# A change to a kernel

A Trainium2 kernel in raw Bass. Each change is traced through the code before it is run; then its result is given, and at the end why.

## The inputs

From the reference program:

~~~python
D_MODEL = 1024
BATCH = 1
SEQ = 256
DEPTH = 2
HEAD_DIM = 64
NORM_EPS = 1e-6
A_HEADS = 8
A_WIDTH = A_HEADS * HEAD_DIM
A_PATTERNS = ((128, 1), (512, 4), (2048, 16))
A_ROT_DIMS = HEAD_DIM // 4
A_ROPE_THETA = 500000.0
B_Q_HEADS = 8
B_KV_HEADS = 2
B_Q_WIDTH = B_Q_HEADS * HEAD_DIM
B_KV_WIDTH = B_KV_HEADS * HEAD_DIM
B_ROPE_THETA = 10000.0
GRID_W = 64
Q_BLOCK = 128
IN_SPLITS = (A_WIDTH, A_WIDTH, A_WIDTH, B_Q_WIDTH, B_KV_WIDTH, B_KV_WIDTH, D_MODEL, D_MODEL)
IN_COLS = sum(IN_SPLITS)
IN_OFFSETS = tuple(int(v) for v in np.cumsum(IN_SPLITS)[:-1])
N_EXPERTS = 32
N_GROUPS = 4
EXPERTS_PER_GROUP = N_EXPERTS // N_GROUPS
TOP_K = 2
D_FF_EXPERT = D_MODEL // 2
MOE_BLOCK = 256
kernel_name = "hybrid_dilated_gqa_grouped_moe_block"
_drawn_inputs = setup_inputs
def setup_inputs(seed: int = 0) -> dict:
    key = jax.random.key(seed)
    ks = jax.random.split(key, 18)
    def nrm(k, shape, scale):
        return jax.random.normal(k, shape, jnp.float32) * scale
    return {
        "x": nrm(ks[0], (BATCH, SEQ, D_MODEL), 1.0),
        "c": nrm(ks[1], (BATCH, D_MODEL), 1.0),
        "w_ada": nrm(ks[2], (DEPTH, D_MODEL, 6 * D_MODEL), 0.5 * D_MODEL ** -0.5),
        "b_ada": nrm(ks[3], (DEPTH, 6 * D_MODEL), 0.02),
        "g_mix": 1.0 + nrm(ks[4], (DEPTH, D_MODEL), 0.02),
        "w_in": nrm(ks[5], (DEPTH, D_MODEL, IN_COLS), D_MODEL ** -0.5),
        "qn_a": 1.0 + nrm(ks[6], (DEPTH, HEAD_DIM), 0.02),
        "kn_a": 1.0 + nrm(ks[7], (DEPTH, HEAD_DIM), 0.02),
        "qn_b": 1.0 + nrm(ks[8], (DEPTH, HEAD_DIM), 0.02),
        "kn_b": 1.0 + nrm(ks[9], (DEPTH, HEAD_DIM), 0.02),
        "w_pa": nrm(ks[10], (DEPTH, A_WIDTH, D_MODEL), A_WIDTH ** -0.5),
        "w_pb": nrm(ks[11], (DEPTH, B_Q_WIDTH, D_MODEL), B_Q_WIDTH ** -0.5),
        "w_out": nrm(ks[12], (DEPTH, D_MODEL, D_MODEL), D_MODEL ** -0.5),
        "g_ffn": 1.0 + nrm(ks[13], (DEPTH, D_MODEL), 0.02),
        "w_router": nrm(ks[14], (D_MODEL, N_EXPERTS), D_MODEL ** -0.5),
        "w_gate": nrm(ks[15], (DEPTH, N_EXPERTS, D_MODEL, D_FF_EXPERT), D_MODEL ** -0.5),
        "w_up": nrm(ks[16], (DEPTH, N_EXPERTS, D_MODEL, D_FF_EXPERT), D_MODEL ** -0.5),
        "w_down": nrm(ks[17], (DEPTH, N_EXPERTS, D_FF_EXPERT, D_MODEL), D_FF_EXPERT ** -0.5),
    }
def setup_inputs(seed=0):
    import zlib
    import numpy as np
    out = dict(_drawn_inputs(seed))
    spreads = {}
    factors = {'g_mix': 5.549, 'qn_a': 8.0, 'kn_a': 5.848, 'qn_b': 8.0, 'kn_b': 5.854}
    for name, (base, spread) in spreads.items():
        noise = np.random.default_rng([zlib.crc32(name.encode()), seed]).standard_normal(out[name].shape)
        drawn = base * np.exp(spread * noise) if base else spread * noise
        out[name] = jnp.asarray(drawn.astype(out[name].dtype))
    for name, factor in factors.items():
        out[name] = (out[name] * factor).astype(out[name].dtype)
    return out
~~~

## The kernel

This version passes the check below. Parts that the changes do not touch are left out, as marked.

~~~python
from contextlib import ExitStack
import numpy as np
import concourse.bass as bass
from concourse import mybir
ALU = mybir.AluOpType
ACT = mybir.ActivationFunctionType
AX = mybir.AxisListType
F32 = mybir.dt.float32
I32 = mybir.dt.int32
P = 128
D = 1024
T = 256
DEPTH = 2
DC = D // P
TT = T // P
E = 64
HA = 8
KVB = 2
NH = 2 * HA
AW = HA * E
IN_COLS = 3 * AW + AW + 2 * KVB * E + 2 * D
NE = 32
NG = 4
EG = NE // NG
FF = D // 2
FC = FF // P
W = 64
NBLK = T // W
SLOTS = 2 * T
SPAD = SLOTS + W
EPS = 1e-6
QSCALE = E ** -0.5
MASKED = -1e37
RSQRT_MAGIC = 1597463007.0
RING = 6
RW = 4096
C_ID, C_ONE, C_UP, C_MASK = 0, 128, 256, 384
C_COSA, C_SINA = 896, 928
C_COSB, C_SINB = 960, 1088
C_IOTA, C_DESC = 1216, 1728
NCONST = 1736
def constants():
    k = np.zeros((P, NCONST), np.float32)
    k[:, C_ID:C_ID + P] = np.eye(P)
    k[:, C_ONE:C_ONE + P] = 1.0
    k[:, C_UP:C_UP + P] = np.triu(np.ones((P, P)), 1)
    t = np.arange(T)
    gap = np.abs(t[:, None] - t[None, :])
    count = (gap <= 64).astype(int) + (gap % 4 == 0) + (gap % 16 == 0)
    mask = np.where(count > 0, np.log(np.maximum(count, 1)) / QSCALE, MASKED)
    def rotary(pos, half, theta):
        freq = np.float32(theta) ** (-np.arange(half, dtype=np.float32) / np.float32(half))
        ang = (pos.astype(np.float32)[:, None] * freq.astype(np.float32)).astype(np.float32).astype(np.float64)
        cos, sin = np.cos(ang), np.sin(ang)
        return np.concatenate([cos, cos], 1), np.concatenate([-sin, sin], 1)
    ca, sa = rotary(t, 8, 500000.0)
    cr, sr = rotary(t // 64, 16, 10000.0)
    cc, sc = rotary(t % 64, 16, 10000.0)
    cb, sb = np.concatenate([cr, cc], 1), np.concatenate([sr, sc], 1)
    for n in range(TT):
        rows = slice(n * P, (n + 1) * P)
        k[:, C_MASK + n * T:C_MASK + (n + 1) * T] = mask[rows]
        k[:, C_COSA + n * 16:C_COSA + (n + 1) * 16] = ca[rows]
        k[:, C_SINA + n * 16:C_SINA + (n + 1) * 16] = sa[rows]
        k[:, C_COSB + n * E:C_COSB + (n + 1) * E] = cb[rows]
        k[:, C_SINB + n * E:C_SINB + (n + 1) * E] = sb[rows]
    k[:, C_IOTA:C_IOTA + SLOTS] = np.arange(SLOTS)
    k[:, C_DESC:C_DESC + EG] = EG - np.arange(EG)
    return k
ADA = [(l, j, kh) for l in range(DEPTH) for j in range(6) for kh in range(2)]
BATCH = [(0, 4), (4, 12), (12, 24)]
Z_KINDS = ["qa", "ka", "kb", "qb", "va"]
ZN = [(k, t) for k in Z_KINDS for t in range(TT)]
QN = [(k, t) for k in ("qa", "ka", "kb", "qb") for t in range(TT)]
Z_COLS = {"qa": (0, 512), "ka": (512, 512), "va": (1024, 512), "qb": (1536, 512), "kb": (2048, 256)}
GATE_COL = IN_COLS - 2 * D
def filler(l, h):
    q, r = divmod(h, 4)
    if l == 0:
        a = 4 + 5 * q
        return [[("gate", 4 * q), ("gate", 4 * q + 1)],
                [("gate", 4 * q + 2), ("gate", 4 * q + 3), ("ada", a)],
                [("ada", a + 1), ("ada", a + 2)],
                [("ada", a + 3), ("ada", a + 4)]][r]
    return [("gate", h)]
def weight_items():
    items = [("ada", n) for n in range(4)]
    for l in range(DEPTH):
        items += [("z", l, k) for k in Z_KINDS]
        for h in range(NH):
            for f in filler(l, h):
                if f[0] == "ada":
                    items.append(f)
                elif f[1] % 4 == 0:
                    items.append(("gate", l, f[1] // 4))
        items += [("pa", l), ("pb", l), ("out", l, 0), ("out", l, 1)]
        items += [(w, l, e) for e in range(NE) for w in ("wg", "wu", "wd")]
    return items
def psum_groups():
    g = [("XT", q) for q in range(4)]
    for l in range(DEPTH):
        g += [("MS", l, 0), ("RB", l, 0)]
        for n, k in enumerate(Z_KINDS):
            g += [("Z", l, k, t) for t in range(TT)]
            if n:
                g += [("QT", l, Z_KINDS[n - 1], t) for t in range(TT)]
        for h in range(NH + 1):
            if h < NH:
                g.append(("S", l, h))
            if h >= 1:
                g.append(("PT", l, h - 1))
            if h < NH:
                for f in filler(l, h):
                    if f[0] == "gate" and f[1] % 2 == 0:
                        g.append(("G", l, f[1] // 2))
            if h >= 1:
                if (h - 1) % 4 == 0:
                    g.append(("O", l, (h - 1) // 4))
                if (h - 1) % 4 == 3:
                    g.append(("YT", l, (h - 1) // 4))
        for n in ("PA", "PB", "OUT"):
            g += [(n, l, q) for q in range(4)]
        g += [("MS", l, 1), ("RB", l, 1)]
        g += [("RT", l)] + [("H2", l, q) for q in range(4)]
        g += [("CNT", l), ("START", l), ("POS", l)]
        g += [("XS", l, c) for c in range(DC)] + [("WT", l, q) for q in range(2)]
        g += [("MOE", l)]
        g += [("YS", l, q) for q in range(8)] + [("CMB", l, q) for q in range(4)]
    g += [("FIN", q) for q in range(4)]
    return g
NBANK = 7
def plan_banks():
    place, before, owner, full = {}, {}, [None] * NBANK, [0] * NBANK
    n = 0
    for g in psum_groups():
        if g[0] == "MOE":
            before[g] = [o for o in owner[:6] if o is not None]
            for b in range(6):
                owner[b] = g
            n = 0
            continue
        if g[0] == "O":
            b = NBANK - 1
        else:
            b = n % (NBANK - 1)
            n += 1
        before[g] = [owner[b]] if owner[b] is not None else []
        full[b] += 1
        place[g] = (b, full[b])
        owner[b] = g
    return place, before
def build(nc, x, c, w_ada, b_ada, g_mix, w_in, qn_a, kn_a, qn_b, kn_b, w_pa, w_pb, w_out, g_ffn,
          w_router, w_gate, w_up, w_down, const, out, overflow_at=W):
    place, before = plan_banks()
    items = weight_items()
    index = {it: n for n, it in enumerate(items)}
    ctx = ExitStack()
    with ctx:
        def sb(name, shape, dt=F32):
            return ctx.enter_context(nc.sbuf_tensor(name, shape, dt))
        def sem(name):
            return ctx.enter_context(nc.semaphore(name))
        ring = sb("ring", [P, RING, RW])
        xT = sb("xT", [P, DC, T])
        hT = sb("hT", [P, DC, T])
        con = sb("con", [P, NCONST])
        g_sb = sb("g_sb", [P, 2, DEPTH, DC])
        qk_gain = sb("qk_gain", [P, 4, DEPTH, E])
        b_sb = sb("b_sb", [P, DEPTH, 6, DC])
        wr_sb = sb("wr_sb", [P, DC, NE])
        c_sb = sb("c_sb", [P, DC])
        cond = sb("cond", [P, DC])
        mod = sb("mod", [P, DEPTH, 6, DC])
        mscale = sb("mscale", [P, DEPTH, 2, DC])
        ghalf = sb("ghalf", [P, DEPTH, DC])
        nw = sb("nw", [P, 4, 8])
        rstd = sb("rstd", [P, 8])
        diag = sb("diag", [P, TT, P])
        ccol = sb("ccol", [NE, P])
        tables = [sb(f"table{l}", [1, NBLK * NE + 1], I32) for l in range(DEPTH)]
        mx = sb("mx", [P, 2, TT])
        nmax = sb("nmax", [P, 2, TT])
        den = sb("den", [P, 2, TT, 4])
        rden = sb("rden", [P, 2, TT, 4])
        WORK = 20224
        work = sb("work", [P, WORK])
        at = [0]
        def part(n):
            a = work[:, at[0]:at[0] + n]
            at[0] += n
            assert at[0] <= WORK
            return a
        va = part(TT * AW).rearrange("p (t n) -> p t n", t=TT)
        vb = part(TT * KVB * E).rearrange("p (t n) -> p t n", t=TT)
        qT = {"qa": part(4 * T).rearrange("p (c t) -> p c t", c=4),
              "ka": part(4 * T).rearrange("p (c t) -> p c t", c=4),
              "qb": part(4 * T).rearrange("p (c t) -> p c t", c=4),
              "kb": part(2 * T).rearrange("p (c t) -> p c t", c=2)}
        zsq = part(2 * AW).rearrange("p (b n) -> p b n", b=2)
        zraw = part(2 * AW).rearrange("p (b n) -> p b n", b=2)
        zq = part(2 * AW).rearrange("p (b n) -> p b n", b=2)
        ztmp = part(2 * AW).rearrange("p (b n) -> p b n", b=2)
        gth = part(2 * DC * T).rearrange("p (b c t) -> p b c t", b=2, c=DC)
        ybr = part(2 * TT * AW).rearrange("p (b t n) -> p b t n", b=2, t=TT)
        yT = part(2 * 4 * T).rearrange("p (b c t) -> p b c t", b=2, c=4)
        sm = part(2 * TT * T).rearrange("p (b t n) -> p b t n", b=2, t=TT)
        pr = part(2 * TT * T).rearrange("p (b t n) -> p b t n", b=2, t=TT)
        pT = part(2 * TT * T).rearrange("p (b t n) -> p b t n", b=2, t=TT)
        at[0] = 0
        xs = part(DC * SPAD).rearrange("p (c s) -> p c s", c=DC)
        ys = part(DC * SPAD).rearrange("p (c s) -> p c s", c=DC)
        sel_s = part(TT * SLOTS).rearrange("p (t s) -> p t s", t=TT)
        sel_w = part(TT * SLOTS).rearrange("p (t s) -> p t s", t=TT)
        sel_t = part(TT * SLOTS).rearrange("p (t s) -> p t s", t=TT)
        h2 = part(TT * D).rearrange("p (t c n) -> p t c n", t=TT, c=DC)
        wT = part(4 * T).rearrange("p (s t) -> p s t", s=4)
        xblk = part(2 * DC * W).rearrange("p (b c s) -> p b c s", b=2, c=DC)
        th = part(2 * FC * W).rearrange("p (b f s) -> p b f s", b=2, f=FC)
        sw = part(2 * FC * W).rearrange("p (b f s) -> p b f s", b=2, f=FC)
        hb = part(2 * FC * W).rearrange("p (b f s) -> p b f s", b=2, f=FC)
        rt = part(24 * TT * NE).rearrange("p (r n) -> p r n", r=24)
        yd = work[:, 0:4 * D].rearrange("p (s d) -> p s d", s=4)
        xin = work[:, 0:TT * D].rearrange("p (t d) -> p t d", t=TT)
        fin = work[:, 4096:4096 + TT * D].rearrange("p (t n c) -> p t n c", t=TT, c=DC)
        ident = con[:, C_ID:C_ID + P]
        ones = con[:, C_ONE:C_ONE + P]
        upper = con[:, C_UP:C_UP + P]
        iota = con[:, C_IOTA:C_IOTA + SLOTS]
        desc = con[:, C_DESC:C_DESC + EG]
        bank = [ctx.enter_context(nc.psum_tensor(f"bank{b}", [P, 512], F32)) for b in range(8)]
        ada_ps = bank[7]
        def ps(g):
            return bank[place[g][0]]
        landed = [sem(f"weights_landed{s}") for s in range(RING)]
        full = [sem(f"bank_full{b}") for b in range(NBANK)]
        s_in = [sem(f"input_landed{n}") for n in range(14)]
        s_xT = sem("xT_chunk_ready")
        s_cexp = sem("cond_tanh")
        s_cond = sem("cond_ready")
        s_ada = sem("ada_item_used")
        s_mod = sem("mod_ready")
        s_sq = sem("squares_ready")
        s_ms = sem("mean_square_taken")
        s_diag = sem("rstd_diag_ready")
        s_hn = sem("h_normed")
        s_h = sem("h_ready")
        s_z = sem("z_copied")
        s_zq = sem("qk_roped")
        s_qT = sem("qkT_ready")
        s_smx = sem("scores_masked")
        s_nm = sem("neg_max_ready")
        s_exp = sem("probs_ready")
        s_pv = sem("values_done")
        s_pT = sem("probsT_ready")
        s_y = sem("branch_quad_ready")
        s_yT = sem("branchT_quad_ready")
        s_g = sem("gate_tanh_ready")
        s_ma = sem("branch_a_gated")
        s_mb = sem("branch_b_gated")
        s_m = sem("merged_ready")
        s_out0 = sem("w_out_first_half_used")
        s_x1 = sem("x_after_mixer")
        s_rmax = sem("router_max_ready")
        s_rexp = sem("router_exp_ready")
        s_sel = sem("selection_ready")
        s_cnt = sem("counts_copied")
        s_start = sem("starts_copied")
        s_tab = sem("table_ready")
        s_slot = sem("slots_taken")
        s_S = sem("gather_matrix_ready")
        s_Wm = sem("combine_matrix_ready")
        s_h2 = sem("h_token_major_ready")
        s_pad = sem("xs_pad_cleared")
        s_xsa = sem("xs_even_ready")
        s_xsv = sem("xs_odd_ready")
        s_wT = sem("combineT_ready")
        s_xb = sem("expert_tokens_ready")
        s_gd = sem("expert_gate_done")
        s_ud = sem("expert_up_done")
        s_yd = sem("expert_down_done")
        s_th = sem("expert_tanh_ready")
        s_sw = sem("expert_swish_ready")
        s_hb = sem("expert_hidden_ready")
        s_ys = sem("expert_result_stored")
        s_yea = sem("results_even_copied")
        s_yev = sem("results_odd_copied")
        s_x2 = sem("x_after_experts")
        s_fin = sem("output_ready")
        s_out = sem("output_stored")
        s_link = sem("dve_step")
        fb = [{n: sem(f"over{l}_{n}") for n in ("landed", "x", "up", "down", "tanh", "swish", "h", "ys")}
              for l in range(DEPTH)]
        XC = [s_xsa, s_xsv]
        def released(g):
            k, r = g[0], g[1:]
            if k == "XT":
                return [(s_xT, r[0] + 1)]
            if k == "FIN":
                return [(s_fin, r[0] + 1)]
            l = r[0]
            if k == "MS":
                return [(s_ms, 2 * l + r[1] + 1)]
            if k == "RB":
                return [(s_hn, 2 * l + r[1] + 1)]
            if k == "Z":
                return [(s_z, 10 * l + ZN.index(r[1:]) + 1)]
            if k == "QT":
                return [(s_qT, 8 * l + QN.index(r[1:]) + 1)]
            if k == "S":
                return [(s_exp, NH * l + r[1] + 1)]
            if k == "PT":
                return [(s_pT, NH * l + r[1] + 1)]
            if k == "G":
                return [(s_g, 8 * l + r[1] + 1)]
            if k == "O":
                return [(s_y, 4 * l + r[1] + 1)]
            if k == "YT":
                return [(s_yT, 4 * l + r[1] + 1)]
            if k == "PA":
                return [(s_ma, 4 * l + r[1] + 1)]
            if k == "PB":
                return [(s_mb, 4 * l + r[1] + 1)]
            if k == "OUT":
                return [(s_x1, 8 * l + 2 * r[1] + 2)]
            if k == "RT":
                return [(s_rexp, l + 1)]
            if k == "H2":
                return [(s_h2, 4 * l + r[1] + 1)]
            if k == "CNT":
                return [(s_cnt, l + 1)]
            if k == "START":
                return [(s_tab, l + 1)]
            if k == "POS":
                return [(s_slot, l + 1)]
            if k == "XS":
                return [(XC[r[1] % 2], 4 * l + r[1] // 2 + 1)]
            if k == "WT":
                return [(s_wT, 2 * l + r[1] + 1)]
            if k == "MOE":
                return [(s_hb, NE * (l + 1)), (s_ys, NE * (l + 1))]
            if k == "YS":
                return [((s_yea, s_yev)[r[1] % 2], 4 * l + r[1] // 2 + 1)]
            assert k == "CMB"
            return [(s_x2, 8 * l + 2 * r[1] + 2)]
        def bank_wait(pe, g):
            for o in before[g]:
                for s, v in released(o):
                    pe.wait_ge(s, v)
        def full_wait(eng, g):
            b, v = place[g]
            eng.wait_ge(full[b], v)
        def full_inc(ins, g):
            ins.then_inc(full[place[g][0]], 1)
# ... lines 354 to 366 left out
        def slot_of(it):
            return index[it] % RING
        def weights_wait(eng, it):
            n = index[it]
            eng.wait_ge(landed[n % RING], 16 * (n // RING + 1))
        def rows_8p(w):
            return w.rearrange("(p c) n -> p c n", p=P)
        def rows_128c(w):
            return w.rearrange("(c p) n -> p c n", p=P)
        def expert_src(k, l, e):
            w = {"wg": w_gate, "wu": w_up, "wd": w_down}[k][l]
            w = w[e] if isinstance(e, int) else w[bass.ds(e, 1)].rearrange("a r n -> (a r) n")
            return rows_128c(w) if k == "wd" else rows_8p(w)
# ... lines 380 to 405 left out
        small = [
            (xin[:, :, :], x[0].rearrange("(t p) d -> p t d", p=P)),
            (con[:, :], const),
            (c_sb[:, :], c[0].rearrange("(p c) -> p c", p=P)),
            (b_sb[:, :, :, :], b_ada.rearrange("l (j p c) -> p l j c", j=6, p=P)),
# ... lines 411 to 415 left out
            (qk_gain[:, 3], kn_b.partition_broadcast(P)),
            (wr_sb[:, :, :], w_router.rearrange("(p c) e -> p c e", p=P)),
        ]
        IN_X, IN_CON, IN_C, IN_B, IN_G, IN_QK, IN_WR = 0, 1, 2, 3, 4, 6, 10
        block = ctx.enter_context(nc.Block())
        @block.sync
        def _(sp):
            def stream(n):
                if n >= RING:
                    sp.wait_ge(*used(items[n - RING]))
                load(sp, items[n])
            n = 0
            for l in range(DEPTH):
# ... lines 429 to 440 left out
                sp.wait_ge(s_tab, l + 1)
                count = sp.value_load(tables[l][0:1, NBLK * NE:NBLK * NE + 1], min_val=0, max_val=T)
                with sp.If(count > overflow_at):
                    f = fb[l]
                    sp.wait_ge(s_yd, NE * (l + 1))
                    with sp.Fori(0, NE) as e:
                        sp.wait_ge(f["down"], e * NBLK)
                        for j, k in enumerate(("wg", "wu", "wd")):
                            sp.dma_start(ring[:, j, :].rearrange("p (c n) -> p c n", c=4 if k == "wd" else DC),
                                         expert_src(k, l, e)).then_inc(f["landed"], 16)
                    sp.wait_ge(f["down"], NE * NBLK)
            sp.wait_ge(s_out, 16)
        @block.gpsimd
        def _(pool):
            for n, (dst, src) in enumerate(small):
                pool.dma_start(dst, src).then_inc(s_in[n], 16)
            for l in range(DEPTH):
# ... lines 458 to 463 left out
                def tokens(e, j, steady):
                    if steady:
                        pool.wait_ge(s_ud, e + (NE * l - 1))
                    first = pool.value_load(tables[l][0:1, bass.ds(e, 1)] if steady else tables[l][0:1, e:e + 1],
                                            min_val=0, max_val=SLOTS)
                    pool.tensor_copy(xblk[:, j], xs[:, :, bass.ds(first, W)]).then_inc(s_xb, 1)
                for j in range(2):
                    tokens(j, j, False)
                with pool.Fori(1, NE // 2) as i:
                    for j in range(2):
                        tokens(i * 2 + j, j, True)
                count = pool.value_load(tables[l][0:1, NBLK * NE:NBLK * NE + 1], min_val=0, max_val=T)
                with pool.If(count > overflow_at):
                    f = fb[l]
                    pool.wait_ge(s_ud, NE * (l + 1))
                    with pool.Fori(0, NE) as e:
                        for b in range(NBLK):
                            pool.wait_ge(f["up"], e * NBLK + b)
                            first = pool.value_load(tables[l][0:1, bass.ds(e + b * NE, 1)], min_val=0, max_val=SLOTS)
                            pool.tensor_copy(xblk[:, 0], xs[:, :, bass.ds(first, W)]).then_inc(f["x"], 1)
        @block.scalar
        def _(act):
# ... lines 486 to 491 left out
            def squares(l, w):
                if l == 0 and w == 0:
                    act.wait_ge(s_xT, 4)
                elif w == 0:
                    act.wait_ge(s_x2, 8 * l)
                else:
                    act.wait_ge(s_x1, 8 * (l + 1))
                act.activation(hT[:, :, :], xT[:, :, :], ACT.Square).then_inc(s_sq, 1)
# ... lines 500 to 514 left out
            def qT_out(l, k, t):
                g = ("QT", l, k, t)
                n = 2 if k == "kb" else 4
                full_wait(act, g)
                act.activation(qT[k][:, :, t * P:(t + 1) * P],
                               ps(g)[:, 0:n * P].rearrange("p (c t) -> p c t", c=n), ACT.Copy).then_inc(s_qT, 1)
# ... lines 521 to 529 left out
                    src = sm[:, b, t, :] if h < HA else ps(("S", l, h))[:, t * T:(t + 1) * T]
# ... lines 531 to 533 left out
            def gates(l, p):
                g = ("G", l, p)
                full_wait(act, g)
                act.activation(gth[:, p // 4, 2 * (p % 4):2 * (p % 4) + 2, :],
                               ps(g)[:, :].rearrange("p (c t) -> p c t", c=2), ACT.Tanh, scale=0.5).then_inc(s_g, 1)
            def yT_out(l, q):
                g = ("YT", l, q)
                full_wait(act, g)
                act.activation(yT[:, q // 2, 2 * (q % 2):2 * (q % 2) + 2, :],
                               ps(g)[:, :].rearrange("p (c t) -> p c t", c=2), ACT.Copy).then_inc(s_yT, 1)
            for l in range(DEPTH):
# ... lines 545 to 580 left out
                def tanh_gate(e, j, steady):
                    act.wait_ge(s_gd, e + (NE * l + 1))
                    if steady:
                        act.wait_ge(s_sw, e + (NE * l - 1))
                    act.activation(th[:, j], bank[3 * j][:, 0:FC * W].rearrange("p (f s) -> p f s", f=FC),
                                   ACT.Tanh, scale=0.5).then_inc(s_th, 1)
                def store(e, j, steady):
                    first = act.value_load(tables[l][0:1, bass.ds(e, 1)] if steady else tables[l][0:1, e:e + 1],
                                           min_val=0, max_val=SLOTS)
                    act.wait_ge(s_yd, e + (NE * l + 1))
                    act.wait_ge(s_ys, e + NE * l)
                    act.activation(ys[:, :, bass.ds(first, W)],
                                   bank[3 * j + 2][:, :].rearrange("p (c s) -> p c s", c=DC), ACT.Copy).then_inc(s_ys, 1)
                for j in range(2):
                    tanh_gate(j, j, False)
                    store(j, j, False)
                with act.Fori(1, NE // 2) as i:
                    for j in range(2):
                        tanh_gate(i * 2 + j, j, True)
                        store(i * 2 + j, j, True)
                count = act.value_load(tables[l][0:1, NBLK * NE:NBLK * NE + 1], min_val=0, max_val=T)
                with act.If(count > overflow_at):
                    f = fb[l]
                    with act.Fori(0, NE) as e:
                        for b in range(NBLK):
                            act.wait_ge(f["up"], e * NBLK + (b + 1))
                            act.activation(th[:, 0], bank[0][:, 0:FC * W].rearrange("p (f s) -> p f s", f=FC),
                                           ACT.Tanh, scale=0.5).then_inc(f["tanh"], 1)
                            first = act.value_load(tables[l][0:1, bass.ds(e + b * NE, 1)], min_val=0, max_val=SLOTS)
                            act.wait_ge(f["down"], e * NBLK + (b + 1))
                            act.activation(ys[:, :, bass.ds(first, W)],
                                           bank[2][:, :].rearrange("p (c s) -> p c s", c=DC),
                                           ACT.Copy).then_inc(f["ys"], 1)
                            act.wait_ge(f["ys"], e * NBLK + (b + 1))
                for q in range(0, 8, 2):
                    g = ("YS", l, q)
# ... lines 617 to 628 left out
        def _(dve):
            steps = [0]
            def link(ins):
                steps[0] += 1
                ins.then_inc(s_link, 1)
                dve.wait_ge(s_link, steps[0])
            def inv_sqrt(n):
                v, y, nh, t = nw[:, 0, 0:n], rstd[:, 0:n], nw[:, 1, 0:n], nw[:, 2, 0:n]
                link(dve.tensor_scalar(t.bitcast(I32), v.bitcast(I32), 1, None, ALU.logical_shift_right))
                link(dve.tensor_scalar(y.bitcast(I32), t.bitcast(I32), -1.0, RSQRT_MAGIC, ALU.mult, ALU.add))
                dve.tensor_scalar(nh, v, -0.5, None, ALU.mult)
                for _ in range(3):
                    link(dve.tensor_tensor(t, y, y, ALU.mult))
                    link(dve.tensor_tensor(t, t, nh, ALU.mult))
                    link(dve.scalar_tensor_tensor(y, t, 1.5, y, ALU.add, ALU.mult))
# ... lines 644 to 748 left out
            def pT_out(l, h):
                g = ("PT", l, h)
                full_wait(dve, g)
                if h >= 2 and (h - 2) % 4 == 3:
                    full_wait(dve, ("O", l, (h - 2) // 4))
                elif h >= 2:
                    dve.wait_ge(s_pv, 12 * l + 3 * ((h - 2) // 4) + (h - 2) % 4 + 1)
                dve.tensor_copy(pT[:, h % 2], ps(g)[:, :].rearrange("p (s t) -> p s t", s=TT)).then_inc(s_pT, 1)
            def quad_out(l, q):
                g = ("O", l, q)
                br = q // 2
                dve.wait_ge(s_exp, NH * l + 4 * q + 4)
                link(dve.reciprocal(rden[:, q % 2], den[:, q % 2]))
                full_wait(dve, g)
                for t in range(TT):
                    ins = dve.tensor_tensor(
                        ybr[:, br, t, (q % 2) * 256:(q % 2) * 256 + 256].rearrange("p (h e) -> p h e", e=E),
                        ps(g)[:, t * 256:(t + 1) * 256].rearrange("p (h e) -> p h e", e=E),
                        rden[:, q % 2, t].unsqueeze(2).to_broadcast([P, 4, E]), ALU.mult)
                ins.then_inc(s_y, 1)
# ... lines 769 to 786 left out
            def residual(l, name, gate, s):
                for cc in range(DC):
                    g = (name, l, cc // 2)
                    full_wait(dve, g)
                    dve.scalar_tensor_tensor(xT[:, cc, :], ps(g)[:, (cc % 2) * T:(cc % 2 + 1) * T], gate[:, cc:cc + 1],
                                             xT[:, cc, :], ALU.mult, ALU.add).then_inc(s, 1)
            def route(l):
# ... lines 794 to 807 left out
                def first_max(src, best, onehot):
                    link(dve.tensor_reduce(col(best), tg(src), AX.X, ALU.max))
                    link(dve.tensor_tensor(tg(4), tg(src), bc(best), ALU.is_equal))
                    link(dve.tensor_tensor(tg(4), tg(4), d, ALU.mult))
                    link(dve.tensor_reduce(col(5), tg(4), AX.X, ALU.max))
                    link(dve.tensor_tensor(tg(onehot), tg(4), bc(5), ALU.is_equal))
# ... lines 814 to 835 left out
                link(dve.tensor_reduce(rt[0:1, 21, 0:1], st[0:1, NE:2 * NE], AX.X, ALU.max))
                link(dve.tensor_copy(tables[l][0:1, NBLK * NE:NBLK * NE + 1], rt[0:1, 21, 0:1]))
                link(dve.tensor_copy(rt[:, 22, 0:NE], st[:, 0:NE]))
                for b in range(NBLK):
                    ins = dve.tensor_scalar(tables[l][0:1, b * NE:(b + 1) * NE], rt[0:1, 22, 0:NE], float(b * W), float(SLOTS),
                                            ALU.add, ALU.min)
# ... lines 842 to 863 left out
            def swish(e, j, l, steady):
                g = bank[3 * j][:, 0:FC * W].rearrange("p (f s) -> p f s", f=FC)
                u = bank[3 * j + 1][:, 0:FC * W].rearrange("p (f s) -> p f s", f=FC)
                dve.wait_ge(s_th, e + (NE * l + 1))
                dve.scalar_tensor_tensor(sw[:, j], th[:, j], 1.0, g, ALU.add, ALU.mult).then_inc(s_sw, 1)
                dve.wait_ge(s_sw, e + (NE * l + 1))
                dve.wait_ge(s_ud, e + (NE * l + 1))
                if steady:
                    dve.wait_ge(s_yd, e + (NE * l - 1))
                dve.scalar_tensor_tensor(hb[:, j], sw[:, j], 0.5, u, ALU.mult, ALU.mult).then_inc(s_hb, 1)
            for l in range(DEPTH):
# ... lines 875 to 899 left out
                with dve.Fori(1, NE // 2) as i:
                    for j in range(2):
                        swish(i * 2 + j, j, l, True)
                count = dve.value_load(tables[l][0:1, NBLK * NE:NBLK * NE + 1], min_val=0, max_val=T)
                with dve.If(count > overflow_at):
                    f = fb[l]
                    g = bank[0][:, 0:FC * W].rearrange("p (f s) -> p f s", f=FC)
                    u = bank[1][:, 0:FC * W].rearrange("p (f s) -> p f s", f=FC)
                    dve.wait_ge(s_yd, NE * (l + 1))
                    with dve.Fori(0, NE) as e:
                        for b in range(NBLK):
                            dve.wait_ge(f["tanh"], e * NBLK + (b + 1))
                            dve.scalar_tensor_tensor(sw[:, 0], th[:, 0], 1.0, g, ALU.add, ALU.mult).then_inc(f["swish"], 1)
                            dve.wait_ge(f["swish"], e * NBLK + (b + 1))
                            dve.scalar_tensor_tensor(hb[:, 0], sw[:, 0], 0.5, u, ALU.mult, ALU.mult).then_inc(f["h"], 1)
                for q in range(1, 8, 2):
# ... lines 916 to 920 left out
        def _(pe):
            order = iter(psum_groups())
            def begin(g):
                assert next(order) == g, g
                bank_wait(pe, g)
# ... lines 926 to 983 left out
            def qk_T(l, k, t):
                q = 8 * l + QN.index((k, t))
                g = ("QT", l, k, t)
                begin(g)
                pe.wait_ge(s_zq, q + 1)
                for n in range(2 if k == "kb" else 4):
                    ins = pe.transpose(ps(g)[:, n * P:(n + 1) * P], zq[:, q % 2, n * P:(n + 1) * P], ident)
                full_inc(ins, g)
            def scores(l, h):
                g = ("S", l, h)
                begin(g)
                half = 64 * (h % 2)
                if h < HA:
                    pe.wait_ge(s_qT, 8 * l + 4)
                    q, k = qT["qa"][half:half + 64, h // 2], qT["ka"][half:half + 64, h // 2]
                else:
                    pe.wait_ge(s_qT, 8 * l + 8)
                    q, k = qT["qb"][half:half + 64, (h - HA) // 2], qT["kb"][half:half + 64, (h - HA) // 4]
                for t in range(TT):
                    ins = pe.matmul(ps(g)[:, t * T:(t + 1) * T], q[:, t * P:(t + 1) * P], k, start=True, stop=True)
                full_inc(ins, g)
            def probs_T(l, h):
                g = ("PT", l, h)
                begin(g)
                pe.wait_ge(s_exp, NH * l + h + 1)
                for s in range(TT):
                    for t in range(TT):
                        ins = pe.transpose(ps(g)[:, (s * TT + t) * P:(s * TT + t + 1) * P],
                                           pr[:, h % 2, t, s * P:(s + 1) * P], ident)
                full_inc(ins, g)
            def values(l, h):
                g = ("O", l, h // 4)
                if h % 4 == 0:
                    begin(g)
                if h == 0:
                    pe.wait_ge(s_z, 10 * l + ZN.index(("va", TT - 1)) + 1)
                if h == HA:
                    pe.wait_ge(s_z, 10 * l + ZN.index(("kb", TT - 1)) + 1)
                pe.wait_ge(s_pT, NH * l + h + 1)
                for t in range(TT):
                    o = ps(g)[:, t * 256 + (h % 4) * E:t * 256 + (h % 4 + 1) * E]
                    for s in range(TT):
                        v = va[:, s, h * E:(h + 1) * E] if h < HA else vb[:, s, (h - HA) // 4 * E:((h - HA) // 4 + 1) * E]
                        ins = pe.matmul(o, pT[:, h % 2, s, t * P:(t + 1) * P], v, start=(s == 0), stop=(s == TT - 1))
                if h % 4 == 3:
                    full_inc(ins, g)
                else:
                    ins.then_inc(s_pv, 1)
            def branch_T(l, q):
                g = ("YT", l, q)
                begin(g)
                pe.wait_ge(s_y, 4 * l + q + 1)
                for n in range(4):
                    pair, t = divmod(n, TT)
                    a = (q % 2) * 256 + pair * P
                    ins = pe.transpose(ps(g)[:, n * P:(n + 1) * P], ybr[:, q // 2, t, a:a + P], ident)
                full_inc(ins, g)
            def gate(l, m):
                it = ("gate", l, m // 4)
                wt = ring[:, slot_of(it), :].rearrange("p (c n) -> p c n", c=DC)
                g = ("G", l, m // 2)
                if m % 2 == 0:
                    begin(g)
                if m % 4 == 0:
                    weights_wait(pe, it)
                for cc in range(DC):
                    ins = pe.matmul(ps(g)[:, (m % 2) * T:(m % 2 + 1) * T], wt[:, cc, (m % 4) * P:(m % 4 + 1) * P],
                                    hT[:, cc, :], start=(cc == 0), stop=(cc == DC - 1))
                if m % 2:
                    full_inc(ins, g)
            def project(l, name, it, br):
                wt = ring[:, slot_of(it), :].rearrange("p (c n) -> p c n", c=4)
                for q in range(4):
                    g = (name, l, q)
                    begin(g)
                    if q == 0:
                        weights_wait(pe, it)
                        pe.wait_ge(s_yT, 4 * l + 2 * br + 2)
                    for u in range(2):
                        m = 2 * q + u
                        for k in range(4):
                            ins = pe.matmul(ps(g)[:, u * T:(u + 1) * T], wt[:, k, m * P:(m + 1) * P], yT[:, br, k, :],
                                            start=(k == 0), stop=(k == 3))
                    full_inc(ins, g)
            def project_out(l):
                for half in range(2):
                    it = ("out", l, half)
                    weights_wait(pe, it)
                    wt = ring[:, slot_of(it), :].rearrange("p (c n) -> p c n", c=4)
                    for q in range(4):
                        g = ("OUT", l, q)
                        if half == 0:
                            begin(g)
                        for u in range(2):
                            cc = 2 * q + u
                            for k in range(4):
                                if q == 0 and u == 0 and k % 2 == 0:
                                    pe.wait_ge(s_m, 4 * l + (4 * half + k) // 2 + 1)
                                ins = pe.matmul(ps(g)[:, u * T:(u + 1) * T], wt[:, k, cc:D:DC], gth[:, 0, 4 * half + k, :],
                                                start=(half == 0 and u == 0 and k == 0), stop=(half == 1 and k == 3),
                                                skip_group_check=True)
                        if half == 1:
                            full_inc(ins, g)
                    if half == 0:
                        ins.then_inc(s_out0, 1)
            def route(l):
                g = ("RT", l)
                begin(g)
                pe.wait_ge(s_in[IN_WR], 16)
                pe.wait_ge(s_h, 16 * l + 16)
                for t in range(TT):
                    for cc in range(DC):
                        ins = pe.matmul(ps(g)[:, t * NE:(t + 1) * NE], hT[:, cc, t * P:(t + 1) * P], wr_sb[:, cc, :],
                                        start=(cc == 0), stop=(cc == DC - 1))
                full_inc(ins, g)
                for q in range(4):
                    g = ("H2", l, q)
                    begin(g)
                    for n in range(4):
                        t, cc = q // 2, 4 * (q % 2) + n
                        ins = pe.transpose(ps(g)[:, n * P:(n + 1) * P], hT[:, cc, t * P:(t + 1) * P], ident)
                    full_inc(ins, g)
                sel = rt[:, 15, :]
                g = ("CNT", l)
                begin(g)
                pe.wait_ge(s_sel, l + 1)
                for t in range(TT):
                    ins = pe.matmul(ps(g)[0:NE, 0:P], sel[:, t * NE:(t + 1) * NE], ones, start=(t == 0), stop=(t == TT - 1))
                full_inc(ins, g)
                g = ("START", l)
                begin(g)
                for t in range(TT):
                    pe.matmul(ps(g)[:, NE:2 * NE], ones, sel[:, t * NE:(t + 1) * NE], start=(t == 0), stop=(t == TT - 1))
                pe.wait_ge(s_cnt, l + 1)
                ins = pe.matmul(ps(g)[:, 0:NE], ccol[:, :], upper[0:NE, 0:NE], start=True, stop=True)
                full_inc(ins, g)
                g = ("POS", l)
                begin(g)
                pe.matmul(ps(g)[:, 0:NE], upper, sel[:, 0:NE], start=True, stop=True)
                pe.matmul(ps(g)[:, NE:2 * NE], ones, sel[:, 0:NE], start=True, stop=False)
                ins = pe.matmul(ps(g)[:, NE:2 * NE], upper, sel[:, NE:2 * NE], start=False, stop=True)
                full_inc(ins, g)
                for cc in range(DC):
                    g = ("XS", l, cc)
                    begin(g)
                    if cc == 0:
                        pe.wait_ge(s_h2, 4 * l + 4)
                    for t in range(TT):
                        if cc == 0:
                            pe.wait_ge(s_S, TT * l + t + 1)
                        ins = pe.matmul(ps(g)[:, :], h2[:, t, cc, :], sel_s[:, t], start=(t == 0), stop=(t == TT - 1))
                    full_inc(ins, g)
                for q in range(2):
                    g = ("WT", l, q)
                    begin(g)
                    if q == 0:
                        pe.wait_ge(s_Wm, TT * (l + 1))
                    for n in range(4):
                        s, t = 2 * q + n // TT, n % TT
                        ins = pe.transpose(ps(g)[:, n * P:(n + 1) * P], sel_w[:, t, s * P:(s + 1) * P], ident)
                    full_inc(ins, g)
            def gate_up(wt, dst, xb, s):
                wv = wt.rearrange("p (c n) -> p c n", c=DC)
                for m in range(FC):
                    for cc in range(DC):
                        ins = pe.matmul(dst[:, m * W:(m + 1) * W], wv[:, cc, m * P:(m + 1) * P], xb[:, cc, :],
                                        start=(cc == 0), stop=(cc == DC - 1))
                ins.then_inc(s, 1)
            def down(wt, dst, hid, s):
                wv = wt.rearrange("p (c n) -> p c n", c=FC)
                for cc in range(DC):
                    for m in range(FC):
                        ins = pe.matmul(dst[:, cc * W:(cc + 1) * W], wv[:, m, cc * P:(cc + 1) * P], hid[:, m, :],
                                        start=(m == 0), stop=(m == FC - 1))
                ins.then_inc(s, 1)
            def expert(l, i, j, steady):
                e = i * 2 + j
                n = index[("wg", l, 0)] + 3 * j
                lw = lambda k: pe.wait_ge(landed[(n + k) % RING], i * 16 + 16 * ((n + k) // RING + 1))
                pe.wait_ge(s_xb, e + (NE * l + 1))
                lw(0)
                gate_up(ring[:, n % RING, :], bank[3 * j], xblk[:, j], s_gd)
                lw(1)
                gate_up(ring[:, (n + 1) % RING, :], bank[3 * j + 1], xblk[:, j], s_ud)
                if steady:
                    pe.wait_ge(s_ys, e + (NE * l - 1))
                pe.wait_ge(s_hb, e + (NE * l + 1))
                lw(2)
                down(ring[:, (n + 2) % RING, :], bank[3 * j + 2], hb[:, j], s_yd)
            def experts(l):
                begin(("MOE", l))
                for j in range(2):
                    expert(l, 0, j, False)
                with pe.Fori(1, NE // 2) as i:
                    for j in range(2):
                        expert(l, i, j, True)
                count = pe.value_load(tables[l][0:1, NBLK * NE:NBLK * NE + 1], min_val=0, max_val=T)
                with pe.If(count > overflow_at):
                    f = fb[l]
                    pe.wait_ge(s_ys, NE * (l + 1))
                    with pe.Fori(0, NE) as e:
                        pe.wait_ge(f["landed"], e * 48 + 48)
                        for b in range(NBLK):
                            pe.wait_ge(f["x"], e * NBLK + (b + 1))
                            gate_up2(f)
                            pe.wait_ge(f["h"], e * NBLK + (b + 1))
                            pe.wait_ge(f["ys"], e * NBLK + b)
                            down(ring[:, 2, :], bank[2], hb[:, 0], f["down"])
            def gate_up2(f):
                wv = ring[:, 0:2, :].rearrange("p w (c n) -> p w c n", c=DC)
                for w in range(2):
                    for m in range(FC):
                        for cc in range(DC):
                            ins = pe.matmul(bank[w][:, m * W:(m + 1) * W], wv[:, w, cc, m * P:(m + 1) * P],
                                            xblk[:, 0, cc, :], start=(cc == 0), stop=(cc == DC - 1))
                ins.then_inc(f["up"], 1)
            def combine(l):
                for q in range(8):
                    g = ("YS", l, q)
                    begin(g)
                    if q == 0:
                        pe.wait_ge(s_ys, NE * (l + 1))
                    for n in range(4):
                        s, cc = q // 2, 4 * (q % 2) + n
                        ins = pe.transpose(ps(g)[:, n * P:(n + 1) * P], ys[:, cc, s * P:(s + 1) * P], ident)
                    full_inc(ins, g)
                for q in range(4):
                    g = ("CMB", l, q)
                    begin(g)
                    if q == 0:
                        pe.wait_ge(s_yea, 4 * (l + 1))
                        pe.wait_ge(s_yev, 4 * (l + 1))
                        pe.wait_ge(s_wT, 2 * (l + 1))
                    for u in range(2):
                        for s in range(4):
                            ins = pe.matmul(ps(g)[:, u * T:(u + 1) * T], yd[:, s, 2 * q + u:D:DC], wT[:, s, :],
                                            start=(s == 0), stop=(s == 3))
                    full_inc(ins, g)
            norm(0, 0)
            for n in range(4):
                ada(n)
            for l in range(DEPTH):
                if l:
                    norm(l, 0)
                for n, k in enumerate(Z_KINDS):
                    z(l, k)
                    if n:
                        for t in range(TT):
                            qk_T(l, Z_KINDS[n - 1], t)
                for h in range(NH + 1):
                    if h < NH:
                        scores(l, h)
                    if h >= 1:
                        probs_T(l, h - 1)
                    if h < NH:
                        for f in filler(l, h):
                            if f[0] == "gate":
                                gate(l, f[1])
                            else:
                                ada(f[1])
                    if h >= 1:
                        values(l, h - 1)
                        if (h - 1) % 4 == 3:
                            branch_T(l, (h - 1) // 4)
                project(l, "PA", ("pa", l), 0)
                project(l, "PB", ("pb", l), 1)
                project_out(l)
                norm(l, 1)
                route(l)
                experts(l)
                combine(l)
            for q in range(4):
                g = ("FIN", q)
                begin(g)
                if q == 0:
                    pe.wait_ge(s_x2, 8 * DEPTH)
                for n in range(4):
                    ins = pe.transpose(ps(g)[:, n * P:(n + 1) * P],
                                       xT[:, 4 * (q % 2) + n, (q // 2) * P:(q // 2 + 1) * P], ident)
                full_inc(ins, g)
_INS = ["x", "c", "w_ada", "b_ada", "g_mix", "w_in", "qn_a", "kn_a", "qn_b", "kn_b", "w_pa", "w_pb", "w_out",
        "g_ffn", "w_router", "w_gate", "w_up", "w_down"]
def kernel(**inputs):
    import concourse.bacc as _bacc
    from concourse.bass_utils import run_bass_kernel_spmd as _run
    nc = _bacc.Bacc("TRN2", target_bir_lowering=False, num_devices=1)
    arrays, args = {}, []
    given = [(name, np.ascontiguousarray(inputs[name])) for name in _INS] + [("const", constants())]
    for name, a in given:
        arrays[f"in_{name}_dram"] = a
        args.append(nc.dram_tensor(f"in_{name}_dram", a.shape, mybir.dt.from_np(a.dtype), kind="ExternalInput").ap())
    args.append(nc.dram_tensor("out_0_dram", (1, T, D), F32, kind="ExternalOutput").ap())
    build(nc, *args)
    r = _run(nc, [arrays], core_ids=[0])
    return r.results[0]["out_0_dram"]
~~~

## The check

Each version is built for the chip and then run in the instruction-level simulator with its race detector on. The run must end, and the outputs must be finite and agree with the reference within bounds. A version can fail by a data race, a semaphore race, a deadlock, NaN or inf, wrong values, a read of memory that it has not written, or a refusal by the build. The simulator fills memory that was never written with NaN and refuses most reads of bytes that still belong to an earlier tile.

## Change 1, to the kernel above

~~~diff
--- before.py
+++ after.py
@@ -150,7 +150,7 @@
         owner[b] = g
     return place, before
 def build(nc, x, c, w_ada, b_ada, g_mix, w_in, qn_a, kn_a, qn_b, kn_b, w_pa, w_pb, w_out, g_ffn,
-          w_router, w_gate, w_up, w_down, const, out, overflow_at=W):
+          w_router, w_gate, w_up, w_down, const, out, overflow_at=8):
     place, before = plan_banks()
     items = weight_items()
     index = {it: n for n, it in enumerate(items)}
@@ -1189,6 +1189,7 @@
                             pe.wait_ge(f["h"], e * NBLK + (b + 1))
                             pe.wait_ge(f["ys"], e * NBLK + b)
                             down(ring[:, 2, :], bank[2], hb[:, 0], f["down"])
+                    pe.wait_ge(f["ys"], NE * NBLK)
             def gate_up2(f):
                 wv = ring[:, 0:2, :].rearrange("p w (c n) -> p w c n", c=DC)
                 for w in range(2):
~~~

### Trace

1. Hunk 1: the default of `overflow_at` drops from `W` = 64 to 8. It touches the `If(count > overflow_at)` in five engine programs, and so buffers `ring` slots 0..2, `xblk[:,0]`, `th[:,0]`, `sw[:,0]`, `hb[:,0]`, `ys`, banks 0..2 and the `fb[l]` semaphores. Hunk 2: `pe.wait_ge(f["ys"], NE * NBLK)`, that is 128, after PE's overflow `Fori`, inside the `If`.

2. Is the branch now taken? `count` is the maximum of 32 expert counts that sum to 512, so it is at least 16 > 8 in both layers. SP, Pool, Act, DVE and PE load the same table cell and take the branch together.

3. Entry. SP waits `s_yd` 32(l+1), so PE has finished with every ring slot, and PE had waited for each landing. Pool waits `s_ud` 32(l+1), so `xblk` is read out. PE waits `s_ys` 32(l+1), so bank 2 is drained; its main `down` waits on `s_hb` cover the readers of banks 0 and 1. DVE waits `s_yd`, so `hb` is free. Act has no entry wait, but its first one is `f["up"]` >= 1, which follows PE's waits; `s_hb` also covers the last read of `th`.

4. Weights. For e=0 SP waits `f["down"]` 0 and issues three DMAs, +48. PE waits `e * 48 + 48`: 48, then 816 at e=16, 1536 at e=31. Can a later DMA fill an earlier count? Expert e+1's loads wait `f["down"]` 4(e+1), after PE passed the full count. The Trainium skill's DMA page warns that DMAs sharing a semaphore can satisfy an intermediate count; here the wait is for the full total of all in flight.

5. First trip, e=0, b=0. Pool waits up 0, copies, x=1. PE waits x 1, runs `gate_up2` into banks 0 and 1, up=1. Act waits up 1, tanh=1. DVE waits tanh 1, swish=1, waits it, h=1. PE waits h 1, ys 0, writes bank 2, down=1. Act waits down 1, stores, ys=1, then waits ys 1.

6. Second trip, b=1. Pool waits up 1 before rewriting `xblk[:,0]`. PE's matmuls into banks 0 and 1 follow its h 1 wait, after Act's and DVE's reads. Is `hb[:,0]` rewritten under the previous `down`? DVE waits tanh 2, from up 2, whose matmul follows that `down`; the TensorE page says matmuls complete in program order. Bank 2 is rewritten only after ys 1.

7. Middle trip e=16, b=2: Pool up 66, PE x 67, h 67, ys 66, Act up 67 and down 67. Last trip e=31, b=3: x 128, h 128, ys 127, down 128, ys 128. Every increment to the next value depends on the waits for the former one, so no count is met early and no wait lacks its producer.

8. Addresses and values: table entry b*32+e is min(start+64b, 512), so a window ends at 576 = `SPAD`. Do four windows per expert spoil results? Expert e writes from start_e onward; a later expert rewrites its own positions and none before its start. Each position's last writer below 512 is its owner, since a count cannot exceed 256. The owner's windows cover its rows; clamped windows land in the pad, which `combine` does not read. `xs` pad clearing is partly in left-out lines (Pool's loop head), but the main path already reads that pad for late experts.

9. Overflow weights: `wv[:, w, cc]` takes slots 0 and 1 as gate and up, slot 2 as down, matching j order and the c=8, c=8, c=4 layouts. The arithmetic is the main path's.

10. Exit. Could PE transpose `ys` while Act's 128th store runs? Before its first transposes `combine` waits only `s_ys` and the MOE group, long satisfied; the added wait on 128 closes it. `yd` overlays `xs`: its copies wait on PE's transposes, after x 128, so Pool's reads are over. Bank 0 and 1 readers ended at h 128, bank 2's at ys 128. SP's next layer loads follow `f["down"]` 128.

11. Left out: ada, exps, head_max, load, merge, norm, route, take_mod, used and z_out in part, including the increment of `s_tab`; nothing in the branch changes them.

12. Weighing: no fault was found. The riskiest access is PE's first YS transpose of `ys` after the overflow stores, closed by `pe.wait_ge(f["ys"], NE * NBLK)`. The forecast is that the version passes.

Verdict before the run: it passes the check (chance of passing: 90 in 100).

### Result

The version passed the check.

## Why change 1 passed

A near version failed with a data race:

~~~text
PsumBankConflict: PSUM bank conflict (core 0): Activation READ(bank2) and the earlier PE WRITE(bank2) both use PSUM bank 2, partitions 0-31, and nothing orders them: the earlier instruction is PE instruction #16799 and engine Activation is only synchronized with PE instructions through #16787.
Prior Instruction I-5775 :  PE Matmult out=[dt.float32@bank2_set+384:[[512, 128], [1, 128]]] in=[dt.float32@con_set:[[1736, 128], [1, 128]], dt.float32@work_set+6464:[[20224, 128], [1, 128]]] start_tensor_calc=True stop_tensor_calc=True is_transpose=True tile_size=(128, 128) tile_position=(0, 0)  update:S[bank_full2]++1
[cut]
~~~

From that version to this one:

~~~diff
--- before.py
+++ after.py
@@ -1190,4 +1190,5 @@
                             pe.wait_ge(f["ys"], e * NBLK + b)
                             down(ring[:, 2, :], bank[2], hb[:, 0], f["down"])
+                    pe.wait_ge(f["ys"], NE * NBLK)
             def gate_up2(f):
                 wv = ring[:, 0:2, :].rearrange("p w (c n) -> p w c n", c=DC)
~~~

The weakest point is PE's exit from the overflow branch. Before the added wait, its last act there is `down(ring[:, 2, :], bank[2], hb[:, 0], f["down"])`. Act then runs a final store that reads `bank[2]`, writes `ys` and raises `f["ys"]` to 128.

After the branch, `combine` has only old guards for its first six YS groups. `begin(g)` checks `released` of the MOE group, which is `s_hb` and `s_ys` at `NE * (l + 1)`, as is `pe.wait_ge(s_ys, NE * (l + 1))`. The main loop met all of these before the overflow began.

The near version shows what follows. The PE write reads `work_set+6464`. `ys` begins at 4608 and 6464 - 4608 = 3 * 576 + 128, so this is `ys[:, 3, 128:256]`, the last transpose of `("YS", l, 2)`, which `plan_banks` puts in bank 2. Twelve transposes end at #16799, so #16787 is the last `down` matmul, the one Act waited for. The Act read is therefore likely the 128th store; the cut message does not print it.

`pe.wait_ge(f["ys"], NE * NBLK)` holds PE until that store is complete, covering both bank 2 and `ys`. The PSUM page of the Trainium skill and the message agree on the rule: two engines on one bank and quadrant need ordering.

The trace in hindsight. The forecast was right. Step 10 decided it: before its first transposes `combine` waits only on `s_ys` and the MOE group, "long satisfied; the added wait on 128 closes it". The near run confirms that this was the gap. The step asked about the transposes reading `ys`, while the message shown names bank 2; the same step covered that with "bank 2's at ys 128". The counts hold: 48, 816 and 1536 for the loads, 66 and 67 at e=16, b=2, and 128 at the end. No step's argument proves false, but the riskiest access named in step 12 is not the one reported: the message names bank 2, and by step 8's min(start+64b, 512) the 128th store writes only the pad, which `combine` does not read, unless expert 31 has more than 192 tokens. Step 8's remark on pad clearing and step 11 rested on left-out lines. The pass settles for the simulator that the taken branch, its four windows per expert and its exit are ordered; the chip was not run.

To carry over. When a change makes a rarely taken branch run, check what its last consumer on another engine still reads or writes, and whether the code after the branch waits on that branch's own semaphore rather than on counts the main path had already met.
